# A change to a kernel

A Trainium2 kernel in raw Bass. Each change is traced through the code before it is run; then its result is given, and at the end why.

## The inputs

From the reference program:

~~~python
D_MODEL = 1024
BATCH = 1
SEQ = 512
DEPTH = 1
DEC_BATCH = 8
DEC_SEQ = 16
PAST_LEN = 1024
CHUNK = 64
GLA_BLOCK = 16
EPS = 1e-6
SSD_HEADS = 16
SSD_HEAD_DIM = 64
SSD_INNER = SSD_HEADS * SSD_HEAD_DIM
SSD_GROUPS = 2
SSD_STATE = 128
SSD_CONV = 4
SSD_CONV_DIM = SSD_INNER + 2 * SSD_GROUPS * SSD_STATE
GLA_HEADS = 4
GLA_DK = 128
GLA_DV = 256
GLA_RANK = 16
GLA_TAU = 16.0
ML_HEADS = 4
ML_DK = 256
ML_DV = 256
ML_INNER = ML_HEADS * ML_DV
FFN_HIDDEN = -(-8 * D_MODEL // (3 * 256)) * 256
IN_SPLITS = (SSD_INNER, SSD_CONV_DIM, SSD_HEADS,
             GLA_HEADS * GLA_DK, GLA_HEADS * GLA_DK, GLA_HEADS * GLA_DV,
             GLA_HEADS * GLA_DV, GLA_RANK,
             ML_HEADS * ML_DK, ML_HEADS * ML_DK, ML_INNER,
             ML_HEADS, ML_HEADS, ML_INNER,
             3 * D_MODEL)
IN_DIM = sum(IN_SPLITS)
kernel_name = 'gated_parallel_ssd_gla_mlstm_stream_step'
~~~

The reference program's inputs, by name, type and shape:

~~~text
x_prompt: float32 [1, 512, 1024]
x_sample: float32 [8, 16, 1024]
c_prompt: float32 [1, 1024]
c_sample: float32 [8, 1024]
state_ssd_conv: float32 [1, 8, 3, 1536]
state_ssd: float32 [1, 8, 16, 64, 128]
state_gla: float32 [1, 8, 4, 128, 256]
state_mlstm_c: float32 [1, 8, 4, 256, 256]
state_mlstm_n: float32 [1, 8, 4, 256]
state_mlstm_m: float32 [1, 8, 4]
w_ada: float32 [1, 1024, 6144]
b_ada: float32 [1, 6144]
g_pre_mix: float32 [1, 1024]
g_post_mix: float32 [1, 1024]
g_pre_ffn: float32 [1, 1024]
g_post_ffn: float32 [1, 1024]
w_in: float32 [1, 1024, 12840]
ssd_conv_w: float32 [1, 4, 1536]
ssd_conv_b: float32 [1, 1536]
ssd_dt_bias: float32 [1, 16]
ssd_a_log: float32 [1, 16]
ssd_d: float32 [1, 16]
ssd_norm: float32 [1, 1024]
gla_w_gate: float32 [1, 16, 512]
gla_b_gate: float32 [1, 512]
gla_norm: float32 [1, 1024]
ml_b_i: float32 [1, 4]
ml_b_f: float32 [1, 4]
ml_b_o: float32 [1, 1024]
ml_norm: float32 [1, 1024]
b_branch: float32 [1, 3072]
w_br_ssd: float32 [1, 1024, 1024]
w_br_gla: float32 [1, 1024, 1024]
w_br_ml: float32 [1, 1024, 1024]
w_out: float32 [1, 1024, 1024]
w_ffn_gate: float32 [1, 1024, 2816]
w_ffn_up: float32 [1, 1024, 2816]
w_ffn_down: float32 [1, 2816, 1024]
~~~

## The kernel

This version passes the check below. Parts that the changes do not touch are left out, as marked.

~~~python
from contextlib import ExitStack
import numpy as np
import concourse.bass as bass
from concourse import mybir
F32 = mybir.dt.float32
F32R = mybir.dt.float32r
BF16 = mybir.dt.bfloat16
ALU = mybir.AluOpType
ACT = mybir.ActivationFunctionType
AX = mybir.AxisListType.X
P = 128
D = 1024
KT = D // P
SEQ, DEC_B, DEC_S = 512, 8, 16
T = SEQ + DEC_B * DEC_S
NT = T // P
NPT = SEQ // P
HALF = T // 2
NSTREAM = 1 + DEC_B
HIST = 3
XBC = 1536
# ... lines 22 to 24 left out
FF = 2816
EPS = 1e-6
NEG = -1e30
CB = 512
# ... lines 29 to 48 left out
def constant_table():
# ... lines 50 to 53 left out
    for v, seg in (("p", np.zeros(P, int)), ("s", i // DEC_S)):
# ... lines 55 to 59 left out
        ends = np.array([np.max(np.where(seg == s)[0]) for s in seg])
# ... lines 61 to 69 left out
class Ctx:
    def __init__(self, nc, stack, tag):
        self.nc, self.stack, self.tag = nc, stack, tag
        self.sems, self.done = {}, []
        stack.callback(self.clear) if tag else None
    def sb(self, name, shape, dt=F32):
        return self.stack.enter_context(self.nc.sbuf_tensor(self.tag + name, shape, dt))
    def ps(self, name, shape, dt=F32):
        return self.stack.enter_context(self.nc.psum_tensor(self.tag + name, shape, dt))
    def sem(self, name):
        if name not in self.sems:
            self.sems[name] = self.stack.enter_context(self.nc.semaphore(self.tag + name))
        return self.sems[name]
# ... lines 83 to 104 left out
ADA_FIRST = 2 * D // CB
ADA_ALL = 6 * D // CB
QUADS = 4
# ... lines 108 to 110 left out
        last = nc.tensor.matmul(acc[j * 32:(j + 1) * 32, :], c_t[:, k, :], w[:, j * CB:(j + 1) * CB],
                                start=(k == 0), stop=(k == KT - 1))
# ... lines 113 to 117 left out
class Area(Ctx):
    def __init__(self, nc, stack, sems, tag, shared=None, single=()):
        self.nc, self.stack, self.tag, self.all, self.shared, self.own = nc, stack, tag, sems, shared, {}
        self.single = single
    def sem(self, name):
        if self.shared is None or name in self.single:
            return self.all.sem(self.tag + name)
        if name not in self.own:
            self.own[name] = self.shared.take()
        return self.own[name]
class SharedSems:
    def __init__(self, sems, name, count):
        self.handles, self.n = [sems.sem("%s%d" % (name, k)) for k in range(count)], 0
# ... lines 131 to 146 left out
WINO_BANK = (0, 1, 4, 2, 3, 0, 3)
class Chunk:
    def __init__(self, kind, how, pieces, dst=0, units=None):
        self.kind, self.how, self.pieces, self.dst = kind, how, pieces, dst
        self.n_units = units or (4 if kind == "CM" else NT)
class Projection:
    RING = 4
    TM = ("copy_tm", "silu_tm", "bias_tm")
    CM = ("copy_cm", "gate_cm")
    def __init__(self, nc, m, chunks, order, pt, pm, gt):
        self.nc, self.m, self.chunks, self.units = nc, m, chunks, order
        self.pt, self.pm, self.gt = pt, pm, gt
        E = m.sem
        self.raw = m.sb("raw", [P, 2, KT, CW])
        self.hi = m.sb("hi", [P, 2, KT, CW], F32R)
        self.lo = m.sb("lo", [P, 2, KT, CW], F32R)
        self.acc = m.ps("acc", [P, 2, 512])
        self.tm_out = m.sb("tm_out", [P, self.RING, CW])
        self.cm_out = m.sb("cm_out", [P, self.RING, HALF])
        self.hi_done, self.lo_done, self.acc_full = E("hi_done"), E("lo_done"), E("acc_full")
        self.loaded = [E("loaded%d" % s) for s in range(4)]
        self.read = [E("read%d" % b) for b in range(2)]
        self.tanh_done, self.biased = E("tanh_done"), E("biased")
        self.tm_stored = [E("tm_stored%d" % r) for r in range(self.RING)]
        self.cm_stored = [E("cm_stored%d" % r) for r in range(self.RING)]
        self.tabulate()
    def how(self, u):
        return self.chunks[self.units[u][0]].how
    def tabulate(self):
        U, N = len(self.units), len(self.chunks)
        self.first, self.final = [None] * N, [None] * N
        self.ring, self.nth, self.bank, self.rank = [], [], [], []
        seen, tm, cm, used = {}, 0, 0, [0] * 8
        for u, (n, x) in enumerate(self.units):
            how = self.chunks[n].how
            self.first[n] = u if self.first[n] is None else self.first[n]
            self.final[n] = u
            self.nth.append(seen.get(how, 0))
# ... lines 185 to 194 stand in the diff
        u_out = self.first[self.first_of("out")]
        self.blocks, self.free_at, held, at = {}, {}, [None] * 8, None
        for n, c in enumerate(self.chunks):
# ... lines 198 to 207 left out
            if c.how in ("wino", "down"):
                if at is None:
                    at = 4 * self.slot[std[-2]]
                    held = [self.final[std[-2 if b // 4 == at // 4 else -1]] for b in range(8)]
# ... lines 212 to 215 left out
                for q, own in enumerate(jobs):
                    own = [b % 8 for b in own]
                    free = max(held[b] for b in own) + 1
                    turn = max(turn, free)
# ... lines 220 to 226 stand in the diff
            if len(std) >= 2:
                back = self.final[std[-2]] + 1
                both = self.first[n] <= back + 1
# ... lines 230 to 238 left out
        order = [n for sp in self.splits for n, q in sp]
        assert order == sorted(order), order
        self.index = {job: k for k, job in enumerate([(0, 0), (0, 1)] + [job for sp in self.splits for job in sp])}
# ... lines 242 to 252 left out
    def load(self, sp, n):
        s = self.slot[n]
        before = [k for k in range(n) if self.slot[k] == s]
        if before:
            sp.wait_ge(self.lo_done, self.index[before[-1], self.last_job[before[-1]]] + 1)
        raw = self.buffers(n)[0]
        for d, w, src in self.chunks[n].pieces:
            dst = raw[:, :, d:d + w] if self.chunks[n].how != "down" else \
                raw.rearrange("p (k c) w -> p k (c w)", k=2)[:, d:d + w]
            sp.dma_start(dst, src).then_inc(self.loaded[s], 16)
    def width(self, n):
        return P if self.chunks[n].how == "small" else CW
    def split_hi(self, act, n, q):
        if self.chunks[n].how in ("wino", "down"):
            return self.block_hi(act, n, q)
        raw, hi, _ = self.buffers(n)
# ... lines 269 to 277 left out
    def split_lo(self, dve, n, q):
        if self.chunks[n].how in ("wino", "down"):
            return self.block_lo(dve, n, q)
        raw, hi, lo = self.buffers(n)
        w, k = self.width(n), slice(4 * q, 4 * q + 4)
        dve.wait_ge(self.hi_done, self.index[n, q] + 1)
# ... lines 284 to 294 left out
        own = self.blocks[n, q]
        flat = part[:].rearrange("p s k c -> p (s k c)")[:, own[0] * 512:(own[-1] + 1) * 512]
        return flat if self.chunks[n].how == "down" else flat.rearrange("p (k c) -> p k c", k=4)
    def block_hi(self, act, n, q):
        if q == 0:
            act.wait_ge(self.loaded[self.slot[n]], self.load_count[n])
        act.wait_ge(self.acc_full, self.free_at[n, q])
# ... lines 302 to 304 left out
    def block_lo(self, dve, n, q):
        if self.chunks[n].how == "wino":
            self.ffn.sum(dve, n, q)
        dve.wait_ge(self.hi_done, self.index[n, q] + 1)
        self.nc.vector.tensor_tensor(self.block(self.lo, n, q), self.block_source(n, q),
                                     self.block(self.hi, n, q).bitcast(F32), ALU.subtract).then_inc(self.lo_done, 1)
    def out(self, u):
        b = self.bank[u]
        return self.acc[:, b] if b < 2 else self.mx[:, b - 2]
    def unit_out(self, n, x):
        return self.out(self.first[n] + x)[:, 0:HALF]
    def multiply(self, pe, u):
# ... lines 317 to 319 left out
        hi, lo = self.buffers(n)[1:] if c.how not in ("wino", "down") else (None, None)
        if c.how == "wino":
            pe.wait_ge(self.lo_done, self.index[n, x] + 1)
        elif u == self.first[n]:
            pe.wait_ge(self.lo_done, self.index[n, self.last_job[n]] + 1)
# ... lines 325 to 331 stand in the diff
        if c.how == "merge":
            self.merge.ready(pe, self.nth[u])
        elif c.how == "out" and c is self.chunks[self.first_of("out")] and x in (0, 2):
# ... lines 335 to 337 left out
        if c.kind == "CM":
            half, j = (x // 2, x % 2) if c.how == "up" else (x % 2, x // 2)
            tok, col = slice(half * HALF, (half + 1) * HALF), slice(j * P, (j + 1) * P)
# ... lines 341 to 347 left out
        else:
            tok = slice(x * P, (x + 1) * P)
# ... lines 350 to 354 left out
        last.then_inc(self.acc_full, 1)
    def ring_free(self, eng, u):
        r = self.ring[u]
        stored = self.cm_stored if self.how(u) in self.CM else self.tm_stored
        if r >= self.RING:
            eng.wait_ge(stored[r % self.RING], 16 * (r // self.RING))
    def evicted(self, eng, u):
        eng.wait_ge(self.read[self.bank[u]], self.rank[u] + 1)
    def act_unit(self, act, u):
# ... lines 364 to 374 left out
        acc, read = self.out(u), self.read[self.bank[u]]
        if c.how in self.CM:
            out = self.cm_out[:, self.ring[u] % self.RING, :]
            act.wait_ge(self.acc_full, u + 1)
# ... lines 379 to 385 left out
        elif c.how in ("copy_tm", "silu_tm"):
# ... lines 387 to 409 left out
        how = self.how(u)
# ... lines 411 to 421 left out
    def act_store(self, act, u):
        n, x = self.units[u]
        c, r = self.chunks[n], self.ring[u]
        if c.how in self.CM:
            self.evicted(act, u)
            dst = self.pt if c.how == "copy_cm" else self.gt
# ... lines 428 to 430 left out
        elif c.how in self.TM:
# ... lines 432 to 436 left out
    def dve_unit(self, dve, u):
# ... lines 438 to 442 left out
        acc, read = self.out(u), self.read[self.bank[u]]
# ... lines 444 to 447 left out
        elif c.how == "bias_tm":
            out = self.tm_out[:, self.ring[u] % self.RING, :]
            dve.wait_ge(self.acc_full, u + 1)
# ... lines 451 to 455 left out
        elif c.how == "merge":
            self.dve_late(dve, u - 1)
            dve.wait_ge(self.acc_full, u + 1)
            self.merge.add(dve, self.nth[u], acc[:, 0:HALF], read)
        elif c.how == "up" and x % 2 == 1:
            dve.wait_ge(self.acc_full, u + 1)
            self.ffn.up(dve, self.nth[u] // 2, acc[:, 0:HALF], read)
        elif c.how == "wino":
            self.dve_late(dve, u - 1)
            self.dve_last(dve, u - 2)
            self.ffn.dve_quarter(dve, u, n, x, acc[:, 0:HALF], read)
# ... lines 467 to 473 stand in the diff
        how = self.how(u)
        if how == "merge" and self.nth[u] >= 32:
            self.merge.split_lo(dve, self.nth[u])
        elif how == "up" and self.units[u][1] % 2 == 1:
            self.ffn.split_lo(dve, self.nth[u] // 2, *self.units[u])
# ... lines 479 to 483 left out
    def landed(self, eng, kinds, last):
        for kind in kinds:
            stored, hows = (self.tm_stored, self.TM) if kind == "tm" else (self.cm_stored, self.CM)
            total = sum(self.how(u) in hows for u in range(last))
            for r in range(self.RING):
                if total > r:
                    eng.wait_ge(stored[r], 16 * ((total - r + self.RING - 1) // self.RING))
# ... lines 491 to 498 left out
    def take_early(self, act, u):
        n, x = self.units[u]
        act.wait_ge(self.acc_full, u + 1)
# ... lines 502 to 517 left out
class Head(Stage):
    ORDER = [(0, k) for k in range(KT)] + [(2, 0)] + [(1, k) for k in range(KT)]
    def __init__(self, nc, m, consts, mx, proj, conv, acts, c_t, table, masks, table_src, c_all, x_rows, w_ada, b_ada,
                 mods, negs, x, xt):
        self.nc, self.m, self.mx, self.ident, self.proj, self.conv = nc, m, mx, consts("ident"), proj, conv
        self.hi, self.lo, self.c_t, self.table, self.masks, self.table_src = *acts, c_t, table, masks, table_src
        self.c_all, self.x_rows, self.b_ada, self.mods, self.negs = c_all, x_rows, b_ada, mods, negs
        self.w_k = w_ada[0].rearrange("(k p) n -> p k n", p=P)
        self.x, self.xt = x, xt
        self.w = m.sb("w", [P, KT, QW])
        self.c_rows, self.c_silu = m.sb("c_rows", [NSTREAM, D]), m.sb("c_silu", [NSTREAM, D])
        self.junk = m.sb("junk", [P, D])
        self.bias, self.rows = m.sb("bias", [P, CB]), m.sb("rows", [P, CB])
        self.stat = m.sb("stat", [P, NT, 3])
        self.power = m.sb("power", [P, 1])
# ... lines 533 to 537 left out
        E = self.m.sem
# ... lines 539 to 553 left out
    def act_start(self, act):
        E, nc = self.m.sem, self.nc
# ... lines 556 to 572 left out
        for part, k in self.ORDER:
# ... lines 574 to 576 left out
            else:
                at = (slice(None), k, slice(0, HALF) if part == 0 else slice(HALF, SEQ))
                last = nc.scalar.activation(self.hi[at], self.xt[at], ACT.Identity, bias=self.mods[:, 0, k, 0:1],
                                            scale=self.mods[:, 1, k, 0:1])
# ... lines 581 to 584 left out
    def pool_start(self, pool):
        E, nc, stat = self.m.sem, self.nc, self.stat
# ... lines 587 to 595 left out
        E, nc = self.m.sem, self.nc
# ... lines 597 to 606 left out
        nc.vector.tensor_tensor(self.rows[:], self.proj.acc[:, 1], self.bias[:], ALU.add).then_inc(E("rows"), 1)
# ... lines 608 to 618 left out
        own = self.xt[:, :, SEQ:T].rearrange("p k (b s) -> p k b s", b=DEC_B)
        wide = lambda part: self.mods[:, part, :, 1:NSTREAM].unsqueeze(3).to_broadcast([P, KT, DEC_B, DEC_S])
        for n, (part, k) in enumerate(self.ORDER):
# ... lines 622 to 643 left out
        E, nc = self.m.sem, self.nc
# ... lines 645 to 683 left out
    STEPS = [("conv", c) for c in range(XBC // P + 2)]
    def __init__(self, nc, m, consts, mx, keep, br_rows, sources, outs, early_rows, keep_cols):
        self.nc, self.m, self.ident, self.mx = nc, m, consts("ident"), mx
        self.sources, self.outs, self.br_rows = sources, outs, br_rows
        self.x_tm, self.b_tm, self.bc_cm, self.br_bias, self.norm_cols, self.g_cols, self.pre_cols = keep
        NC, NH, NR = self.NC, self.NH, self.NR
        self.rows, self.bias_rows = early_rows[0:NR, 0:XBC], early_rows[0:8 * KT, XBC:XBC + P]
        self.cols = keep_cols
        self.raw_p = m.sb("raw_p", [P, 2, HIST + SEQ])
        self.raw_s = m.sb("raw_s", [P, 2, DEC_B, HIST + DEC_S])
        self.sums = m.sb("sums", [P, 2, T])
        self.conv = m.sb("conv", [P, 2, T])
        self.tail = m.sb("tail", [P, 2, HIST + NH])
        self.tail_rows = m.sb("tail_rows", [HIST + NH, NC, P])
        self.flat = mx[:].rearrange("p b n -> p (b n)")
        E = m.sem
        self.rows_in, self.cols_tr, self.cols_ready = E("rows_in"), E("cols_tr"), E("cols_ready")
        self.summed, self.silu_done, self.tok_tr, self.tok_read = E("summed"), E("silu_done"), E("tok_tr"), E("tok_read")
        self.tail_read, self.taken, self.out_stored = E("tail_read"), E("taken"), E("out_stored")
# ... lines 703 to 751 left out
        col = self.cols[:, c, :]
# ... lines 753 to 760 left out
        for dst, src in parts:
# ... lines 762 to 783 left out
        at = self.bank(c) * 512
# ... lines 785 to 794 left out
        at = self.bank(c) * 512
# ... lines 796 to 821 left out
    STEPS = ([("prep", k) for k in (0, 4, 1, 2, 3)]
             + [(ab, i, g) for i in range(NT) for g in range(2) for ab in ("a", "b")]
             + [("end", 0), ("turn", 0)]
             + [("s0", 0), ("s1", 0), ("s0", 1), ("s1", 1), ("y", 0)]
             + [("s0", 2), ("s1", 2), ("s0", 3), ("s1", 3), ("y", 1), ("root", 0), ("norm", 0)])
    def __init__(self, nc, m, consts, masks, mx, par, keep, small_tm, pm, params, state_in, state_prompt, state_sample, y_out,
                 z_landed):
        self.nc, self.m, self.consts, self.masks, self.mx = nc, m, consts, masks, mx
# ... lines 830 to 837 left out
        self.y, self.junk = m.sb("y", [P, 2, D]), m.sb("junk", [P, 512])
# ... lines 839 to 851 left out
        rows = lambda ap: ap.rearrange("(c a) (g j h) q n -> a g c (h q) j n", a=2, g=G, h=2)
# ... lines 853 to 862 left out
        E = self.m.sem
# ... lines 864 to 873 left out
        E = self.m.sem
# ... lines 875 to 880 left out
        E, kind = self.m.sem, step[0]
# ... lines 882 to 912 left out
        E, nc = self.m.sem, self.nc
# ... lines 914 to 924 left out
        E, i, g = self.m.sem, gi // 2, gi % 2
# ... lines 926 to 930 left out
        E, nc, sm, kind = self.m.sem, self.nc, self.sm, step[0]
# ... lines 932 to 951 left out
        elif kind in ("a", "b"):
# ... lines 953 to 979 left out
        E, i = self.m.sem, qi // 4
# ... lines 981 to 983 left out
        for part, da in enumerate((self.da_hi[:].bitcast(F32), self.da_lo[:])):
# ... lines 985 to 987 left out
        E = self.m.sem
# ... lines 989 to 994 left out
        part = self.w[:, g, 4 * half:4 * half + 4, :]
# ... lines 996 to 998 left out
        E, i, g = self.m.sem, gi // 2, gi % 2
# ... lines 1000 to 1003 left out
        E, i, g = self.m.sem, gi // 2, gi % 2
# ... lines 1005 to 1012 left out
        E, i, g = self.m.sem, gi // 2, gi % 2
# ... lines 1014 to 1018 left out
        E, i, g = self.m.sem, gi // 2, gi % 2
# ... lines 1020 to 1025 left out
        E = self.m.sem
# ... lines 1027 to 1032 left out
        E, nc, sm, kind = self.m.sem, self.nc, self.sm, step[0]
# ... lines 1034 to 1130 left out
        E, nc, sq = self.m.sem, self.nc, self.sq[:, i % 2]
# ... lines 1132 to 1136 left out
        E, kind = self.m.sem, step[0]
# ... lines 1138 to 1142 left out
        E, nc = self.m.sem, self.nc
# ... lines 1144 to 1151 left out
        for part in range(2):
# ... lines 1153 to 1155 left out
        E, i, g = self.m.sem, gi // 2, gi % 2
# ... lines 1157 to 1168 left out
        E, nc, sm, kind = self.m.sem, self.nc, self.sm, step[0]
        H, cut, mx = self.H, NPT * self.H, self.mx
# ... lines 1171 to 1268 left out
    STEPS = ([("gate", k) for k in range(3)] + [("ln", 0)]
             + [("tile", s) for s in range(BEGIN[NT - 1] + NL[NT - 1] + 4)]
             + [("mask", 0)] + [("stream", it) for it in range(NI)] + [("root", 0), ("norm", 0)])
    def __init__(self, nc, m, consts, mx, small_cm, pt, pm, w_gate, b_gate, state_in, state_prompt, state_sample, y_out,
                 landed, gr_landed):
        self.nc, self.m, self.consts, self.mx, self.small_cm = nc, m, consts, mx, small_cm
        self.pm, self.w_gate, self.b_gate, self.y_out, self.landed = pm, w_gate, b_gate, y_out, landed
        self.gr_landed = gr_landed
        H, V, W = self.H, self.V, self.W
        self.gb, self.gw = m.sb("gb", [P, W]), m.sb("gw", [RANK, W])
        self.qk, self.v, self.gr = m.sb("qk", [P, 2, 2, H, P]), m.sb("v", [P, 2, D]), m.sb("gr", [P, 2, D])
        self.la = m.sb("la", [P, NT, W])
        self.bc = m.sb("bc", [P, 2, H, P])
        self.ex, self.xf = m.sb("ex", [P, 2, H, P]), m.sb("xf", [P, 2, H, P])
        self.att, self.tmp = m.sb("att", [P, 2, H, P]), m.sb("tmp", [P, H, P])
        self.qg, self.kt, self.kt_tm = m.sb("qg", [P, H, P]), m.sb("kt", [P, H, P]), m.sb("kt_tm", [P, W])
        self.e_last = m.sb("e_last", [P, H, DEC_B])
        self.state = m.sb("state", [P, H, V])
        self.s_in = m.sb("s_in", [P, self.SB, 4, V])
        self.tmp_la = self.s_in[:].rearrange("p s c v -> p (s c v)")[:, 0:NT * W].rearrange("p (t w) -> p t w", t=NT)
        self.q_b, self.k_b = self.xf, self.ex[:].rearrange("p a h t -> p a (h t)")
        self.y, self.junk, self.sq = m.sb("y", [P, D]), m.sb("junk", [P, H, V]), m.sb("sq", [P, 3, H])
        self.power = m.sb("power", [P, H])
        self.q_rows = pt[R_GQ:R_MQ, :].rearrange("(a p) t -> p a t", p=P)
        rows = lambda ap: ap.rearrange("(c a) h k v -> a h k c v", a=2)
        self.state_rows, self.new_rows = rows(state_in), rows(state_sample)
        self.prompt_rows = state_prompt.rearrange("h k v -> k h v")
        self.fb = [sum(n + 2 for n in self.NL[:i]) for i in range(NT)]
        self.lb = [sum(self.NL[:i]) for i in range(NT)]
# ... lines 1298 to 1301 left out
    def out(self, h):
        return self.mx[:, 4 + h // 2, (h % 2) * self.V:(h % 2 + 1) * self.V]
# ... lines 1304 to 1310 left out
        E = self.m.sem
# ... lines 1312 to 1316 left out
        E, s, tok = self.m.sem, i % 2, slice(i * P, (i + 1) * P)
# ... lines 1318 to 1322 left out
        E, s, tok = self.m.sem, i % 2, slice(i * P, (i + 1) * P)
# ... lines 1324 to 1332 left out
        E = self.m.sem
# ... lines 1334 to 1336 left out
        E, kind = self.m.sem, step[0]
# ... lines 1338 to 1373 left out
        E = self.m.sem
# ... lines 1375 to 1381 left out
        E, nc, kind = self.m.sem, self.nc, step[0]
# ... lines 1383 to 1420 left out
        E, nc, sq = self.m.sem, self.nc, self.sq
# ... lines 1422 to 1426 left out
        E, nc, kind, W = self.m.sem, self.nc, step[0], self.W
# ... lines 1428 to 1456 left out
        E, nc, n = self.m.sem, self.nc, self.NL[i]
# ... lines 1458 to 1477 left out
        E, nc, n = self.m.sem, self.nc, self.NL[i]
# ... lines 1479 to 1648 left out
class Mlstm(Stage):
# ... lines 1650 to 1652 left out
    G, F, MI, WI, EM, WT, DC, DEN, REC = range(9)
# ... lines 1654 to 2149 left out
    def __init__(self, nc, m, consts, mx, c_t, w_ada, b_ada, mod, mod_cols, g_cols, more):
        self.mx, self.ident, self.mod_cols, self.g_cols = mx, consts("ident"), mod_cols, g_cols
        self.nc, self.m, self.c_t, self.mod, self.acc = nc, m, c_t, mod, mx[:, 5, :]
        self.w_k = w_ada[0].rearrange("(k p) n -> p k n", p=P)
        self.b_src = b_ada[0, ADA_FIRST * CB:]
        self.w = m.sb("w", [P, self.NB, QW])
        self.rows = m.sb("rows", [P, self.NG, CB])
        self.w_in = [m.sem("in0"), m.sem("in1")] + more
        self.b_in, self.product, self.row_done, self.stored = (m.sem("b_in"), m.sem("product"), m.sem("row_done"),
                                                               m.sem("stored"))
# ... lines 2160 to 2233 left out
    def __init__(self, nc, m, consts, mx, small_cm, small_tm, last_unit, proj):
        self.nc, self.m, self.mx, self.ident = nc, m, mx, consts("ident")
        self.small_cm, self.small_tm, self.last_unit, self.proj = small_cm, small_tm, last_unit, proj
# ... lines 2237 to 2257 left out
    def __init__(self, nc, m, consts, mx, ys, gt, norm_cols, acts, proj, first):
        self.nc, self.m, self.mx, self.ident = nc, m, mx, consts("ident")
        self.ys, self.gt, self.norm_cols, self.proj, self.first = ys, gt, norm_cols, proj, first
        own = m.sb("yt_hi", [P, KT, T], F32R), m.sb("yt_lo", [P, KT, T], F32R)
        self.yt = [own, acts, own]
        self.acts = acts
        self.merged = m.sb("merged", [P, KT, T])
        proj.raw_x = m.sb("raw_x", [P, 2, KT, CW])
        self.y = m.sb("y", [P, 2, D])
        self.gate = m.sb("gate", [P, self.RING, HALF])
        self.tmp = m.sb("tmp", [P, 2, HALF])
# ... lines 2269 to 2339 left out
    def add(self, dve, nth, acc, read):
        E, nc = self.m.sem, self.nc
        i, c = nth // 16, nth % 16
        at = (slice(None), c // 2, slice((c % 2) * HALF, (c % 2 + 1) * HALF))
        dve.wait_ge(E("gate_in%d" % (nth % self.RING)), 16 * (nth // self.RING + 1))
        gate = self.gate[:, nth % self.RING]
        if i == 0:
            nc.vector.scalar_tensor_tensor(self.merged[at], gate, 1.0, acc, ALU.add, ALU.mult).then_inc(read, 1)
            dve.drain().then_inc(E("gated"), 1)
            return
        tmp = self.tmp[:, nth % 2]
        nc.vector.scalar_tensor_tensor(tmp, gate, 1.0, acc, ALU.add, ALU.mult).then_inc(read, 1)
        dve.drain().then_inc(E("gated"), 1)
        nc.vector.tensor_tensor(self.merged[at], self.merged[at], tmp, ALU.add).then_inc(E("summed"), 1)
# ... lines 2354 to 2368 left out
class Norm(Stage):
    STEPS = [(k, t) for t in range(NT) for k in ("root", "sum", "scale", "turn")]
    def __init__(self, nc, m, consts, mx, mod, g_post, x_rows, mod_cols, acts, proj, x1_rows):
        self.x1_rows = x1_rows
        self.nc, self.m, self.mx, self.ident = nc, m, mx, consts("ident")
        self.mod, self.g_post, self.x_rows, self.mod_cols, self.acts, self.proj = mod, g_post, x_rows, mod_cols, acts, proj
        self.mix, self.res = m.sb("mix", [P, 2, D]), m.sb("res", [P, D])
        m.sb("rest", [P, 2, D])
        with ExitStack() as after:
            own = Ctx(nc, after, "")
            self.f1, self.temps = own.sb("ff_f1", [P, 2, 2, T], F32R), own.sb("ff_temps", [P, 8, HALF])
        self.yf = m.sb("yf", [P, KT, T])
        self.h, self.junk = m.sb("h", [P, D]), m.sb("junk", [P, D])
        self.sg = m.sb("sg", [P, 2, HALF])
        self.stat = m.sb("stat", [P, NT, 6])
        self.power = m.sb("power", [P, 1])
        m.sb("gap", [P, 512])
        self.gate, self.g_rows = m.sb("gate", [P, 2, D]), m.sb("g_rows", [P, D])
# ... lines 2387 to 2448 left out
    def dve(self, dve, step):
        E, nc, (kind, t) = self.m.sem, self.nc, step
        if kind == "sum":
# ... lines 2452 to 2462 left out
            nc.vector.tensor_tensor(mix, mix, self.res[:], ALU.add).then_inc(E("x1"), 1)
        elif kind == "scale":
# ... lines 2465 to 2467 left out
            nc.vector.tensor_scalar(self.h[:], self.mix[:, t % 2], self.stat[:, t, 5:6], None, ALU.mult).then_inc(E("h"), 1)
# ... lines 2469 to 2499 left out
        pe.wait_ge(self.m.sem("lo"), 2 * 3 if x // 2 == 0 else 2 * NT)
class Ffn(Stage):
    NG = FF // P
# ... lines 2503 to 2510 stand in the diff
        self.total = m.sb("total", [P, NT, D])
        self.fs, self.s1, self.temps = (proj.f0, norm.f1), proj.s1, norm.temps
        self.sg, self.f = norm.sg, proj.mo_bias[:, 0:2 * HALF].rearrange("p (s t) -> p s t", s=2)
        spare = [c for c in proj.chunks if c.how == "down"][-2]
# ... lines 2515 to 2523 stand in the diff
        if step[0] == "start":
# ... lines 2525 to 2533 stand in the diff
        E = self.m.sem
        if k >= 2:
# ... lines 2536 to 2551 left out
    def split_hi(self, act, k, n, x):
# ... lines 2553 to 2557 left out
        if j >= 4:
            act.wait_ge(E("down"), 10 * (j // 2 - 1))
# ... lines 2560 to 2565 left out
    def sum(self, dve, n, q):
        E, nc, proj = self.m.sem, self.nc, self.proj
        X = lambda i, l: proj.quarter(n, i, l)
        if q == 0:
            dve.wait_ge(proj.loaded[proj.slot[n]], proj.load_count[n])
# ... lines 2571 to 2583 left out
    def multiply_quarter(self, pe, n, x, out, acc_full):
        nc, (hi, lo) = self.nc, self.norm.acts
        whi, wlo = self.proj.block(self.proj.hi, n, x), self.proj.block(self.proj.lo, n, x)
        second = slice(HALF, 2 * HALF)
        if x in (1, 0, 5):
            ks, tok = (slice(4, 8), slice(0, HALF)) if x == 0 else (slice(0, 4), slice(0, HALF)) if x == 1 else \
# ... lines 2590 to 2599 left out
        last.then_inc(acc_full, 1)
    def act_quarter(self, act, u, n, x, acc, read):
        E, nc, w = self.m.sem, self.nc, self.proj.chunks[n].dst - self.FIRST
        if x == 1:
# ... lines 2604 to 2607 left out
            act.wait_ge(self.proj.acc_full, u + 1)
# ... lines 2609 to 2616 left out
    def dve_quarter(self, dve, u, n, x, acc, read):
        E, nc, proj, w = self.m.sem, self.nc, self.proj, self.proj.chunks[n].dst - self.FIRST
# ... lines 2619 to 2624 left out
        elif x == 4:
            dve.wait_ge(proj.acc_full, u + 1)
# ... lines 2627 to 2630 left out
        elif x == 5:
            dve.wait_ge(proj.acc_full, u + 1)
            add(self.G1, bank(5), self.W).then_inc(free(5), 1)
            dve.drain().then_inc(E("quarter"), 1)
        elif x == 6:
            dve.wait_ge(proj.acc_full, u + 1)
# ... lines 2637 to 2640 left out
            dve.drain()
            for half in range(2):
                dve.wait_ge(E("silu"), 2 * (w + self.FIRST) + half + 1)
# ... lines 2644 to 2684 stand in the diff
        E = self.m.sem
        sp.wait_ge(self.proj.lo_done, self.proj.index[self.spare, 1] + 1)
        sp.dma_start(self.gp[:], rows_of(self.g_post, P)).then_inc(E("gate_in"), 16)
        for v in range(2):
            load_modulation(sp, self.gate_rows[:, v, :], self.mod, 5, E("gate_in"), v == 1)
# ... lines 2690 to 2698 left out
    def act_turned(self, act, k):
# ... lines 2700 to 2702 left out
        act.wait_ge(self.proj.acc_full, self.proj.first[self.proj.first_of("up")])
        act.wait_ge(E("t"), k + 1)
        self.nc.scalar.activation(self.t_hi[:, k], self.t_part(k), ACT.Copy).then_inc(E("t_hi"), 1)
    def dve_turned(self, dve, k):
        E, part = self.m.sem, self.t_part
        if k == 0:
            dve.wait_ge(self.norm.m.sem("hi"), 2 * NT)
# ... lines 2710 to 2717 left out
    def act(self, act, step):
        if step[0] == "turned":
            return self.act_turned(act, step[1])
        if step[0] != "last":
            return
# ... lines 2723 to 2731 stand in the diff
        if step[0] != "last":
# ... lines 2733 to 2738 stand in the diff
        pool.wait_ge(E("squared"), 2 * t + 2)
        nc.gpsimd.tensor_tensor(stat[:, t, 4:5], stat[:, t, 3:4], stat[:, t, 1:2], ALU.add)
        pool.drain()
        nc.gpsimd.tensor_tensor(stat[:, t, 2:3], stat[:, t, 4:5], self.norm.power[:], ALU.pow).then_inc(E("root"), 1)
    def dve(self, dve, step):
        t = step[1]
        E, nc, y = self.m.sem, self.nc, self.total[:, t]
        if step[0] == "turned":
            return self.dve_turned(dve, t)
        if step[0] == "rows":
            return self.dve_start(dve)
        if step[0] != "last":
# ... lines 2751 to 2767 stand in the diff
            col = slice(c * CB, (c + 1) * CB)
            sp.wait_ge(E("y"), 2 * t + c + 1)
            sp.dma_start(self.y_rows(t)[:, col], self.total[:, t, col]).then_inc(E("stored"), 16)
def spread(plan, stage, steps, units, apart=None):
# ... lines 2772 to 2786 left out
def layer(nc, products, consts, masks, act_hi, act_lo, proj, a, outs, c_t, mod, scratch, shared, x_rows, y_rows):
# ... lines 2788 to 2791 left out
    first = lambda how, k=0: proj.first[[n for n, c in enumerate(proj.chunks) if c.how == how][k]]
# ... lines 2793 to 2803 left out
    with ExitStack() as keep:
        early, opening = SharedSems(sems, "shared", 68), SharedSems(sems, "opening", 40)
        late, last, second = early.again(), early.again(), opening.again()
        area = lambda stack, tag, shared=None, single=(): Area(nc, stack, sems, tag, shared, single)
# ... lines 2808 to 2829 left out
    with ExitStack() as own:
        mlstm = Mlstm(nc, area(own, "ml_", late, ("pc_out", "c_out0", "c_out1", "c_out2")), consts, masks, mx, small_tm, pt, pm, a["ml_b_i"][0], a["ml_b_f"][0],
                      a["state_mlstm_c"][0], a["state_mlstm_n"][0], a["state_mlstm_m"][0], [o[0, 0] for o in outs[5:8]],
                      [o[0] for o in outs[11:14]], ys[2], landed(("tm", "cm"), u_mv + 20, "mv"),
                      landed(("tm",), u_mo + 20, "mo"))
# ... lines 2835 to 2845 stand in the diff
                    proj.mo_bias[:, 0:4 * P].rearrange("p (j c) -> p j c", c=P), x, xt)
    conv.PREV = ada.PREV = (head,)
    ssd.PREV, gla.PREV, mlstm.PREV, merge.PREV, norm.PREV = (conv, ada, small), (ssd,), (gla,), (mlstm,), (merge,)
    proj.mo_bias_in = sems.sem("mo_bias")
    proj.head, proj.conv, proj.merge, proj.norm, proj.ffn, proj.mx = head, conv, merge, norm, ffn, mx
    plan = [(ada, "early")]
# ... lines 2852 to 2876 left out
    spread(plan, merge, [], range(u_merge + 14, u_merge + 16))
    spread(plan, merge, merge.STEPS[2 * NT:], range(u_merge + 16, u_merge + 30))
    spread(plan, merge, [], range(u_merge + 30, u_out))
    for u in range(u_out, len(proj.units)):
# ... lines 2881 to 2890 stand in the diff
    early_starts = [s for s, x in plan if x == "early"]
    def enter(eng, stage):
        stage.begin(eng)
        if stage in (mlstm, norm):
# ... lines 2895 to 2907 left out
    with nc.Block() as block:
# ... lines 2909 to 2956 left out
        def _(sp):
# ... lines 2958 to 2976 left out
            sp.wait_ge(ffn.m.sem("stored"), 32 * NT)
    sems.done = opening.handles + early.handles[last.n:]
def projection_chunks(a):
# ... lines 2980 to 2994 left out
    order = [(n, x) for n in range(base - 4) for x in range(chunks[n].n_units)]
    order[1:3] = order[2:0:-1]
    order += [(base - 4 + c, t) for t in range(NT) for c in range(4)]
    at, pairs = {}, FF // P
    def up(j):
        at["up", j] = len(chunks)
        chunks.append(Chunk("CM", "up" if j < Ffn.FIRST else "wino",
                            [(k * P, P, cols(a[name][0], j * P, P)) for k, name in enumerate(("w_ffn_gate", "w_ffn_up"))], j,
                            units=4 if j < Ffn.FIRST else 7))
# ... lines 3004 to 3010 stand in the diff
    for j in range(2, pairs):
        up(j)
# ... lines 3013 to 3019 stand in the diff
        g = Ctx(nc, stack, "")
        scratch = lambda name, shape: nc.dram_tensor(name, shape, F32, kind="Internal").ap()
        mod = scratch("mod", [NSTREAM, 6 * D])
        pt, pm, gt = scratch("pt", [R_ALL, T]), scratch("pm", [T, S_ALL]), scratch("gt", [3 * D, T])
# ... lines 3024 to 3035 left out
        def y_rows(t):
# ... lines 3037 to 3045 left out
        chunks, order = projection_chunks(a)
# ... lines 3047 to 3064 left out
def kernel(**inputs):
# ... lines 3066 to 3073 left out
    args["table"] = nc.dram_tensor("in_table", (P, CONST_ALL + (len(MASKS) - 1) * P), F32, kind="ExternalInput").ap()
    outs = [nc.dram_tensor("out_%d" % i, shape, F32, kind="ExternalOutput").ap() for i, shape in enumerate(_OUTS)]
# ... lines 3076 to 3078 left out
~~~

## The check

Each version is built for the chip and then run in the instruction-level simulator with its race detector on. The run must end, and the outputs must be finite and agree with the reference within bounds. A version can fail by a data race, a semaphore race, a deadlock, NaN or inf, wrong values, a read of memory that it has not written, or a refusal by the build. The simulator fills memory that was never written with NaN and refuses most reads of bytes that still belong to an earlier tile. The race detector takes semaphore waits and drains, with what follows from them, as order. Queue order serves between TensorE's matmuls and transposes, except in the row-tile case below; on another engine it does not order a compute instruction's write after an earlier compute instruction's read, whatever the distance. It also counts as data races, when nothing orders them, two engines on one PSUM bank and 32-partition quadrant, reads included; two matmuls from different row tiles of one tiling mode into one bank and quadrant; and two Pool instructions in which different Q7 cores both read or both write the same 16 partitions, the cores being counted from each operand's start partition. A wait on an engine's compute instruction covers its earlier compute instructions. Most reads of SBUF or PSUM bytes last written under another tensor's name are refused, padding included.

## Change 1, to the kernel above

~~~diff
--- before.py
+++ after.py
@@ -185,10 +185,10 @@
             seen[how] = self.nth[-1] + 1
             self.ring.append(cm if how in self.CM else tm if how in self.TM else None)
             cm, tm = cm + (how in self.CM), tm + (how in self.TM)
-            b = WINO_BANK[x] if how == "wino" else u % 2 if how != "down" else 5 + x if x < 3 else (x - 3) % 4
+            b = WINO_BANK[x] if how == "wino" else u % 2 if how != "down" else Ffn.down_bank(self.chunks[n].dst, x)
             self.bank.append(b)
             self.rank.append(used[b])
-            used[b] += how != "down" or x >= Ffn.HELD
+            used[b] += how != "down" or Ffn.evicted(self.chunks[n].dst, x)
         self.tm, self.cm = tm, cm
         self.slot, self.load_count, counts, std = [], [], [0] * 4, []
         self.splits, self.loads = [[] for _ in range(U)], [[] for _ in range(U)]
@@ -220,7 +220,7 @@
                     self.splits[turn].append((n, q))
                     self.blocks[n, q], self.free_at[n, q] = own, free
                     for c_half, b in enumerate(own):
-                        held[b] = self.first[n] + (q if c.how == "wino" else 8 + c_half)
+                        held[b] = self.first[n] + (q if c.how == "wino" else 9 - c_half)
                 at = jobs[-1][-1] + 1
                 std.append(n)
                 continue
@@ -325,7 +325,7 @@
         if self.rank[u]:
             pe.wait_ge(self.read[self.bank[u]], self.rank[u])
         if c.how == "down":
-            return self.ffn.multiply(pe, self.nth[u], n, x, self.out(u), self.acc_full)
+            return self.ffn.multiply(pe, c.dst, n, x, self.out(u), self.acc_full)
         if c.how == "wino":
             return self.ffn.multiply_quarter(pe, n, x, self.out(u)[:, 0:HALF], self.acc_full)
         ahi, alo = self.acts(c)
@@ -467,7 +467,7 @@
         elif c.how == "down":
             self.dve_late(dve, u - 1)
             self.dve_last(dve, u - 2)
-            self.ffn.add(dve, u, self.nth[u], x, acc, read)
+            self.ffn.add(dve, u, c.dst, x, acc, read)
         if u and c.how not in ("wino", "down", "merge"):
             self.dve_late(dve, u - 1)
     def dve_late(self, dve, u):
@@ -2503,8 +2503,17 @@
     STEPS = [("turned", k) for k in range(5)] + [("start", 0), ("rows", 0), ("x1", 0)] + [("last", t) for t in range(NT)]
     FIRST = 3
     P1, U, V, W, G0, G1, F0, F1 = range(8)
-    HELD = 3
-    def __init__(self, nc, m, norm, mod, g_post, y_rows, proj):
+    HELD = 7
+    DOWN_ORDER = (7, 8, 9, 0, 1, 2, 3, 4, 5, 6)
+    LAST_ORDER = [(0, x) for x in (7, 8, 9, 0, 1, 2, 3)] + [(1, 0), (1, 1), (0, 4), (0, 5), (1, 2), (1, 3), (1, 4), (1, 5),
+                                                           (0, 6), (1, 6), (1, 7), (1, 8), (1, 9)]
+    @staticmethod
+    def down_bank(i, x):
+        return 5 + x - Ffn.HELD if x >= Ffn.HELD else x % 4 if i < Ffn.NG // 2 - 2 else x % 5
+    @staticmethod
+    def evicted(i, x):
+        return x < Ffn.HELD and i != Ffn.NG // 2 - 2
+    def __init__(self, nc, m, norm, mod, g_post, y_rows, proj, ends):
         self.nc, self.m, self.norm, self.mod, self.g_post, self.y_rows, self.proj = nc, m, norm, mod, g_post, y_rows, proj
         proj.read += [m.sem("read%d" % b) for b in range(2, 8)]
         self.t_hi, self.t_lo = m.sb("t_hi", [P, 4, 4, HALF], F32R), m.sb("t_lo", [P, 4, 4, HALF], F32R)
@@ -2515,9 +2524,8 @@
         self.spare = proj.chunks.index(spare)
         self.gate_rows = proj.raw[:, proj.slot[self.spare]].rearrange("p (v k) c -> p v (k c)", v=2)
         self.gp = norm.h
-        raw = proj.raw[:, 1 - proj.slot[self.spare]].rearrange("p (v k) c -> p v (k c)", v=2)
-        yf, temps = norm.yf[:].rearrange("p k t -> p (k t)"), self.temps[:].rearrange("p a c -> p (a c)")
-        self.x1 = [yf[:, 0:D], yf[:, D:2 * D], raw[:, 0], raw[:, 1], temps[:, 8 * HALF - D:]]
+        rows = ends[:].rearrange("p a k t -> p a (k t)").rearrange("p a (t c) -> p a t c", t=NT)
+        self.x1, self.gated = rows[:, 0], rows[:, 1]
     def over(self, eng):
         pass
     def sp(self, sp, step):
@@ -2525,9 +2533,9 @@
             self.sp_start(sp)
         elif step[0] == "x1":
             self.norm.x1_stored(sp, NT)
-            sp.wait_ge(self.proj.acc_full, self.proj.first[self.spare + 1] + 1)
+            sp.wait_ge(self.proj.acc_full, self.proj.first[self.spare])
             for t in range(NT):
-                sp.dma_start(self.x1[t], self.norm.x1_rows[t * P:(t + 1) * P, :]).then_inc(self.m.sem("x1_in%d" % t), 16)
+                sp.dma_start(self.x1[:, t], self.norm.x1_rows[t * P:(t + 1) * P, :]).then_inc(self.m.sem("x1_in%d" % t), 16)
         elif step[0] == "last":
             self.sp_tile(sp, step[1])
     def gate(self, act, k, acc, read):
@@ -2644,41 +2652,43 @@
                 f = self.temps[:, self.F0 + half]
                 nc.vector.tensor_tensor(f, f, self.temps[:, self.G0 + half], ALU.mult)
                 dve.drain().then_inc(E("product"), 1)
-    def multiply(self, pe, nth, n, x, out, acc_full):
+    def multiply(self, pe, i, n, x, out, acc_full):
         E, nc = self.m.sem, self.nc
-        i, t, c = nth // 10, x // 2, x % 2
+        t, c = x // 2, x % 2
+        opens = i == 0 or (x < self.HELD and i != self.NG // 2 - 1)
+        closes = i == self.NG // 2 - 1 or self.evicted(i, x)
         pe.wait_ge(E("f_lo"), 4 * (i + 1))
         tok, col = slice(t * P, (t + 1) * P), slice(c * CB, (c + 1) * CB)
         f = self.fs[i % 2]
         for k in range(2):
             whi, wlo = (self.proj.block(part, n, k)[:, col] for part in (self.proj.hi, self.proj.lo))
-            held = x < self.HELD
-            nc.tensor.matmul(out, f[:, 0, k, tok], wlo, start=(k == 0 and not (held and i)), stop=False)
+            nc.tensor.matmul(out, f[:, 0, k, tok], wlo, start=(k == 0 and opens), stop=False)
             nc.tensor.matmul(out, f[:, 1, k, tok], whi, start=False, stop=False)
-            last = nc.tensor.matmul(out, f[:, 0, k, tok], whi, start=False,
-                                    stop=(k == 1 and (not held or i == self.NG // 2 - 1)))
+            last = nc.tensor.matmul(out, f[:, 0, k, tok], whi, start=False, stop=(k == 1 and closes))
         last.then_inc(acc_full, 1)
-    def add(self, dve, u, nth, x, acc, read):
+    def add(self, dve, u, i, x, acc, read):
         E, nc = self.m.sem, self.nc
-        if nth == 0:
+        final = i == self.NG // 2 - 1
+        t, col = x // 2, slice((x % 2) * CB, (x % 2 + 1) * CB)
+        part = self.total[:, t, col]
+        if final and x >= self.HELD:
+            dve.wait_ge(self.proj.acc_full, u + 1)
+            nc.vector.tensor_tensor(self.gated[:, t, col], acc, self.gate_rows[:, 0 if t < NPT else 1, col], ALU.mult)
+            dve.drain()
+            return
+        if not self.evicted(i, x):
+            return
+        if i == 0 and x == 0:
             self.norm.x1_stored(dve, NT)
-        final = nth >= self.NG // 2 * 10 - 10
-        part = self.total[:, x // 2, (x % 2) * CB:(x % 2 + 1) * CB]
-        if x < self.HELD and not final:
-            return
         dve.wait_ge(self.proj.acc_full, u + 1)
-        if x < self.HELD:
-            nc.vector.tensor_copy(part, acc).then_inc(read, 1)
-        elif nth < 10:
+        if i == 0:
             nc.vector.tensor_copy(part, acc).then_inc(read, 1)
         else:
             nc.vector.tensor_tensor(part, part, acc, ALU.add).then_inc(read, 1)
-        if x == 9:
+        if x == self.DOWN_ORDER[-1]:
             dve.drain().then_inc(E("down"), 10)
         if final:
             dve.drain().then_inc(E("tile"), 1)
-            if x % 2 == 1:
-                self.gated(dve, x // 2)
     def pe(self, pe, step):
         pass
     def sp_start(self, sp):
@@ -2723,9 +2733,15 @@
         t = step[1]
         E, nc, stat = self.m.sem, self.nc, self.norm.stat
         for c in range(2):
-            col = slice(c * CB, (c + 1) * CB)
-            act.wait_ge(E("tile"), 2 * t + c + 1)
-            nc.scalar.activation(self.temps[:].rearrange("p a c -> p (a c)")[:, col], self.total[:, t, col], ACT.Square, scale=D ** -0.5,
+            col, x = slice(c * CB, (c + 1) * CB), 2 * t + c
+            if x < self.HELD:
+                act.wait_ge(E("tile"), x + 1)
+                own = self.total[:, t, col]
+            else:
+                u = self.proj.units.index((self.spare + 1, x))
+                act.wait_ge(self.proj.acc_full, u + 1)
+                own = self.proj.out(u)
+            nc.scalar.activation(self.temps[:].rearrange("p a c -> p (a c)")[:, col], own, ACT.Square, scale=D ** -0.5,
                                  accum_out=stat[:, t, c:c + 1])
             act.drain().then_inc(E("squared"), 1)
     def pool(self, pool, step):
@@ -2733,6 +2749,11 @@
             return
         t = step[1]
         E, nc, stat = self.m.sem, self.nc, self.norm.stat
+        for x in range(2 * t, min(2 * t + 2, self.HELD)):
+            col = slice((x % 2) * CB, (x % 2 + 1) * CB)
+            pool.wait_ge(E("tile"), x + 1)
+            nc.gpsimd.tensor_tensor(self.gated[:, t, col], self.total[:, t, col],
+                                    self.gate_rows[:, 0 if t < NPT else 1, col], ALU.mult).then_inc(E("gated"), 1)
         pool.wait_ge(E("squared"), 2 * t + 1)
         nc.gpsimd.tensor_scalar(stat[:, t, 3:4], stat[:, t, 0:1], 1.0, EPS, ALU.mult, ALU.add)
         pool.drain()
@@ -2751,17 +2772,11 @@
             return
         dve.wait_ge(E("root"), t + 1)
         dve.wait_ge(E("x1_in%d" % t), 16)
+        dve.wait_ge(E("gated"), min(2 * t + 2, self.HELD))
         for c in range(2):
             col = slice(c * CB, (c + 1) * CB)
-            nc.vector.scalar_tensor_tensor(y[:, col], self.slot(t)[:, col], self.norm.stat[:, t, 2:3],
-                                           self.x1[t][:, col], ALU.mult, ALU.add).then_inc(E("y"), 1)
-    def slot(self, t):
-        return self.norm.junk[:] if t % 2 else self.gp[:]
-    def gated(self, dve, t):
-        if t >= 2:
-            dve.wait_ge(self.m.sem("y"), 2 * (t - 1))
-        self.nc.vector.tensor_tensor(self.slot(t), self.total[:, t], self.gate_rows[:, 0 if t < NPT else 1], ALU.mult)
-        dve.drain()
+            nc.vector.scalar_tensor_tensor(y[:, col], self.gated[:, t, col], self.norm.stat[:, t, 2:3],
+                                           self.x1[:, t, col], ALU.mult, ALU.add).then_inc(E("y"), 1)
     def sp_tile(self, sp, t):
         E = self.m.sem
         for c in range(2):
@@ -2835,11 +2850,11 @@
     with ExitStack() as own:
         merge = Merge(nc, area(own, "mg_"), consts, mx, ys, gt, norm_cols, (act_hi, act_lo), proj, u_merge)
     with ExitStack() as own:
-        area(own, "no_").sb("yt", [P, 2, KT, T])
+        ends = area(own, "no_").sb("yt", [P, 2, KT, T])
         norm = Norm(nc, area(own, "no_", last), consts, mx, mod, a["g_post_mix"][0], x_rows, mod_cols, (act_hi, act_lo),
                     proj, ys[0])
     with ExitStack() as own:
-        ffn = Ffn(nc, area(own, "ff_", last, ("stored",)), norm, mod, a["g_post_ffn"][0], y_rows, proj)
+        ffn = Ffn(nc, area(own, "ff_", last, ("stored",)), norm, mod, a["g_post_ffn"][0], y_rows, proj, ends)
     with ExitStack() as own:
         head = Head(nc, area(own, "hd_", opening), consts, mx, proj, conv, (act_hi, act_lo), c_t, table, masks(None),
                     a["table"], (a["c_prompt"], a["c_sample"]), x_rows, a["w_ada"], a["b_ada"], mods,
@@ -2881,10 +2896,10 @@
         plan.append((None, u))
         v = u - u_out - 3
         plan += [(norm, s) for k, s in enumerate(norm.STEPS) if v == 4 * (k // 4) + k % 4]
-        v = u - len(proj.units) + 10
+        v = u - len(proj.units) + 20
         at = {"turned": u_up, "start": proj.first[ffn.spare] + 1, "rows": proj.first[ffn.spare] + 6,
               "x1": proj.first[ffn.spare + 1]}
-        plan += [(ffn, s) for s in ffn.STEPS if (v == min(2 * s[1] + 3, 9) if s[0] == "last" else u == at[s[0]] + ((3, 4, 6, 8, 9)[s[1]] if s[0] == "turned" else 0))]
+        plan += [(ffn, s) for s in ffn.STEPS if (v == (11, 15, 17, 19, 19)[s[1]] if s[0] == "last" else u == at[s[0]] + ((3, 4, 6, 8, 9)[s[1]] if s[0] == "turned" else 0))]
     assert [u for s, u in plan if s is None] == list(range(len(proj.units)))
     for stage in (conv, ada, small, ssd, gla, mlstm, merge, norm, ffn):
         assert [x for s, x in plan if s is stage and x != "early"] == list(stage.STEPS), stage
@@ -3004,7 +3019,7 @@
     def down(i):
         rows = a["w_ffn_down"][0][2 * i * P:2 * (i + 1) * P, :].rearrange("(k p) n -> p k n", p=P)
         chunks.append(Chunk("TM", "down", [(0, 2, rows)], i, units=10))
-        return [(len(chunks) - 1, x) for x in range(10)]
+        return [(len(chunks) - 1, x) for x in Ffn.DOWN_ORDER]
     up(0)
     up(1)
     order += [(at["up", j], x) for half in range(2) for j in range(2) for x in (2 * half, 2 * half + 1)]
@@ -3013,7 +3028,9 @@
         order += [(at["up", j], x) for x in range(7 if j >= Ffn.FIRST else 4)]
         if j % 2 == 0 and j < pairs - 2:
             order += down(j // 2 - 1)
-    order += down(pairs // 2 - 2) + down(pairs // 2 - 1)
+    down(Ffn.NG // 2 - 2)
+    down(Ffn.NG // 2 - 1)
+    order += [(len(chunks) - 2 + last, x) for last, x in Ffn.LAST_ORDER]
     return chunks, order
 def build(nc, a, outs):
     with ExitStack() as stack:
~~~

### Trace

1. The hunks, in order.
- `tabulate`: down banks come from `Ffn.down_bank`; of the down units, `used[b]` counts only those for which `Ffn.evicted` holds.
- `held[b]` for down blocks becomes `first[n] + 9 - c_half`.
- `multiply` and `dve_unit` pass `c.dst` as `i`.
- `Ffn`: `HELD = 7`, `DOWN_ORDER`, `LAST_ORDER`, `down_bank`, `evicted`, argument `ends`.
- `x1` and the new `gated` are views of `ends` ("yt", [P, 2, KT, T]).
- SP "x1": waits `acc_full >= first[spare]`, writes `x1[:, t]`.
- `Ffn.multiply`: `opens` and `closes` set start and stop.
- `Ffn.add`: final x >= 7 multiplies PSUM into `gated`; "down" is incremented at x == 6.
- ACT "last": squares `total` (x < 7) or PSUM (x >= 7).
- Pool "last": writes `gated` for x < 7, semaphore "gated".
- DVE "last": waits "gated"; `slot()` and `gated()` are removed with their wait on "y".
- `layer`: `ends` passed; "last" steps placed at v = 11, 15, 17, 19, 19 with offset 20.
- `projection_chunks`: down units follow `DOWN_ORDER`; the last two chunks follow `LAST_ORDER`.

2. Constants. NG = 2816/128 = 22, so i runs 0..10, `spare` is i = 9 and final is i = 10. NT = 640/128 = 5. `ends` holds 8·640 = 5120 floats per half, so c = 1024 = D and the shapes fit. No new space is allocated.

3. Banks. x = 7, 8, 9 take banks 5, 6, 7 for every i. For i < 9, x = 0..6 takes 0,1,2,3,0,1,2. For i = 9 and 10 it takes 0,1,2,3,4,0,1.
`LAST_ORDER` by v, as (i,x)→bank: 0 (9,7)→5; 1 (9,8)→6; 2 (9,9)→7; 3 (9,0)→0; 4 (9,1)→1; 5 (9,2)→2; 6 (9,3)→3; 7 (10,0)→0; 8 (10,1)→1; 9 (9,4)→4; 10 (9,5)→0; 11 (10,2)→2; 12 (10,3)→3; 13 (10,4)→4; 14 (10,5)→0; 15 (9,6)→1; 16 (10,6)→1; 17 (10,7)→5; 18 (10,8)→6; 19 (10,9)→7.

4. Does an open group get cleared? The Trainium skill, "PSUM — Partial Sum Buffer", says a starting matmul clears the written-bits of the whole bank. Bank 0 sees (9,0) open, (10,0) close, (9,5) open, (10,5) close. Bank 1 sees (9,1), (10,1), (9,6), (10,6). Banks 2, 3 and 4 hold one pair each. `opens` is true for i = 9, x < 7 and false for i = 10. For x >= 7 only i == 0 opens. Wino uses banks 0..4 (`WINO_BANK`), so banks 5..7 stay intact across i. No group is broken.

5. Ranks. `evicted(9, x)` is false, so (9,0) and (10,0) share rank r on bank 0, and `used` becomes r+1 after (10,0). Unit (9,5) waits `read[0] >= r+1`, which the add of (10,0) gives through `.then_inc(read, 1)`. Bank 1 does the same at (9,6). Bank 4 at (9,4) waits on the last wino reader's count. Increments in `add` occur exactly when `evicted` holds, so the counts match. The held banks never increment `read`, and no later unit needs them.

6. "down". It is incremented at x == 6, the last unit of each chunk, for i = 0..8 and 10. Chunk 9 returns before it. The consumer waits `10 * (j // 2 - 1)`, at most 90 for j = 21, which i = 0..8 supply. The drain at x == 6 follows `acc_full >= u+1` of the chunk's last unit, so PE has finished reading `fs`. It also orders one chunk's adds on `total` before the next chunk's.

7. `held[b]`. Units at offsets 8 and 9 both read both k blocks at one column half. With `DOWN_ORDER`, offset 8 is x = 5 (c = 1) and offset 9 is x = 6 (c = 0), so `9 - c_half` matches. For the interleaved last two chunks, `first + 9` is not their last reader, but no block is split after them. The lines that place the splits and the first-unit wait on `lo_done` for down chunks are partly left out. `first[spare+1]` is v = 7, where the printed `u == self.first[n]` wait covers all of chunk 10's jobs.

8. "tile". Final evictions come in the order x = 0,1 (v 7,8), 2,3,4,5 (v 11..14), 6 (v 16). The count x+1 therefore marks x. ACT and Pool wait `E("tile"), x + 1` before reading `total`, which is correct. Pool reads only SBUF operands over all 128 partitions from partition 0, which is legal. Its "gated" count reaches 2, 4, 6, 7, 7, equal to `min(2*t+2, HELD)`.

9. Overwrite of `total` by y. DVE waits "root" t+1, which follows "squared" 2t+2, and waits "gated". Both readers of `total[:, t]` finish first. Each t has its own `gated` slice, so the removed wait on "y" is not needed.

10. Placement and deadlock. Last 0 sits after v = 11 and needs tiles from v = 7, 8. Last 1 after v = 15 needs v = 11, 12. Last 2 after v = 17 needs v = 13, 14. Last 3 and 4 after v = 19 need v = 16..19. Every DVE producer stands earlier in DVE's stream than its "last" step, so no cycle forms in the printed lines.

11. `ends` aliasing. The x1 DMA writes under the name "yt" before DVE reads it behind `x1_in%d`. `gated` is written under that name before its read. The bytes are shared with `yt_hi`/`yt_lo` and `t_hi`/`t_lo`. SP waits `acc_full >= first[spare]`, which means all wino units have completed on PE. Pool writes follow "tile", which is later still. This closes for the PE readers of `t_hi`/`t_lo`.

12. The held banks at the end. Two engines now read banks 5, 6 and 7.
DVE in `add`, final x >= 7: `dve.wait_ge(self.proj.acc_full, u + 1)`, then `tensor_tensor(self.gated[:, t, col], acc, ...)`, then `dve.drain()` with no increment.
ACT in "last": `act.wait_ge(self.proj.acc_full, u + 1)`, `own = self.proj.out(u)`, then the Square activation.
Take x = 9, v = 19, bank 7. Both engines wait on the same `acc_full` value and read all 128 partitions of the bank. Does anything put DVE's read before ACT's? ACT's latest printed DVE-derived wait is "tile" 7, in last 3 at c = 0, and that increment comes from v = 16, before DVE's reads at v = 17, 18, 19. The DVE branch increments nothing, so no later wait can name those reads.
Does anything put ACT's read first? DVE sees ACT only through "root". Before v = 17 it has waited root 2, and before v = 18 root 3. Those cover "squared" up to 6, that is x <= 5. Roots 4 and 5 are awaited only after v = 19.
So the pair on bank 5 (x = 7), and likewise on banks 6 and 7, is unordered. The check counts two engines on one bank and quadrant as a race, reads included. The Trainium skill, "PSUM — Partial Sum Buffer", reports the same collision for a ScalarE read against a VectorE read.

13. Remaining checks. The DVE multiply has one PSUM input and ACT may read PSUM, so the build should accept both. The "rows" step at v = 6 precedes the first uses of `gate_rows`, and Pool is ordered after it through "tile". Its body is left out.

14. Weighing. Banks, ranks, start flags, "down", "tile" and "gated" counts all close, and no deadlock or refusal appears in the printed lines. The unordered ScalarE and VectorE reads of banks 5, 6 and 7 in the last three units lack order on every schedule. The run should reach them, and the detector should report a PSUM bank conflict, first on bank 5 at x = 7.

Verdict before the run: it fails with a data race (chance of passing: 5 in 100).

### Result

The version failed with a data race.

~~~text
PsumBankConflict: PSUM bank conflict (core 0): Activation READ(mx) and the earlier DVE READ(mx) both use PSUM bank 5, partitions 0-31, and nothing orders them: the earlier instruction is DVE instruction #1909 and engine Activation is only synchronized with DVE instructions through #1908.
Prior Instruction I-7247 : DVE TensorTensor wait:S[pj_acc_full]>=543 out=[dt.float32@no_yt_set+8704:[[10240, 128], [1, 512]]] in=[dt.float32@mx_set+1536:[[3072, 128], [1, 512]], dt.float32@pj_raw_set+512:[[4096, 128], [1, 512]]] op=AluOpType.mult 
Current Instruction I-3322 : ACT Activation wait:S[pj_acc_full]>=543 out=[dt.float32@ff_temps_set+512:[[2560, 128], [1, 512]], dt.float32@no_stat_set+19:[[30, 128], [1, 1]]] in=[dt.float32@mx_set+1536:[[3072, 128], [1, 512]], 0, 0.03125, 0] func=ActivationFunctionType.Square 
~~~

## Trying a fix

Step 12 found it: x = 7 on bank 5, DVE #1909 against ACT's Square, both behind `acc_full` 543. DVE must publish its read before ACT's. Extending "tile" to counts 8, 9 and 10 does so for all three banks without another semaphore.

~~~diff
--- before.py
+++ after.py
@@ -2675,5 +2675,5 @@
             dve.wait_ge(self.proj.acc_full, u + 1)
             nc.vector.tensor_tensor(self.gated[:, t, col], acc, self.gate_rows[:, 0 if t < NPT else 1, col], ALU.mult)
-            dve.drain()
+            dve.drain().then_inc(E("tile"), 1)
             return
         if not self.evicted(i, x):
@@ -2741,4 +2741,5 @@
                 u = self.proj.units.index((self.spare + 1, x))
                 act.wait_ge(self.proj.acc_full, u + 1)
+                act.wait_ge(E("tile"), x + 1)
                 own = self.proj.out(u)
             nc.scalar.activation(self.temps[:].rearrange("p a c -> p (a c)")[:, col], own, ACT.Square, scale=D ** -0.5,
~~~

Final units run x = 0 to 9 in order, so "tile" counts 8, 9 and 10 name DVE's finished reads of banks 5, 6 and 7, each before ACT's. The DVE units need nothing from last 3 or 4, so no cycle forms. Earlier waits on counts up to 7 keep their meaning. The remaining risk is a fault in the unreached tail, such as the y writes; its printed waits close. Chance of passing: 90 in 100.

The patched version passed the check.

The passing run confirms the cure: "tile" puts DVE's reads of the three banks before ACT's. The patched version was not run on a chip. ACT's Square for x >= 7 now waits until DVE's multiply has drained; PSUM is still read directly. The `acc_full` wait kept before the new one is spare, since DVE waits for the same count. No other place needs mending. The "must" of the try holds only for the order it chose: the rule is also met where ACT's read is ordered before DVE's.

## Why change 1 failed

The rule that decides the case, in the check and in the Trainium skill, "PSUM — Partial Sum Buffer", is that two engines on one bank and quadrant must be ordered, reads included. In the kernel before the change, DVE copied or added the banks into `total`, and ACT read `total` in SBUF behind "tile".

By that page, overlapping reads on a chip raise `PSUM_COLLISION` (status 1004) and mostly return wrong data (not run on a chip).

The trace in hindsight. Step 12 decided it, and step 14 named the bank that the message reports.

Step 6 is false in "x == 6, the last unit of each chunk": for i = 10, x = 6 is v = 16, and x = 7, 8, 9 follow at v = 17 to 19. Step 12 is false in "DVE sees ACT only through "root"": DVE also waits on `hi_done` and "silu", before these reads. Its "so no later wait can name those reads" is false too: a wait on the increment of a later DVE compute instruction covers earlier DVE reads, as "y" from last 2 would cover x = 7, but ACT's printed "last" step does not wait on "y". None of these changes the finding.

Steps 7 and 13 rested on left-out lines, and step 11 on an inferred aliasing of `ends`. The patched version keeps that code and passes, which settles those doubts for the check only.

To carry over. When a change lets a second engine read or write a PSUM bank, check that in each 32-partition quadrant they share, one engine's access is ordered after the other's completion, directly or through other waits, whichever columns they touch and even if both only read. A wait by both on the matmul's semaphore alone does not order them.
